# A change to a kernel

A Trainium2 kernel in raw Bass. Each change is traced through the code before it is run; then its result is given, and at the end why.

## The inputs

From the reference program:

~~~python
D_MODEL = 1024
BATCH = 1
SEQ = 256
DEPTH = 2
HEAD_DIM = 64
MIX_WIDTH = D_MODEL
MOBA_HEADS = 6
MLSTM_HEADS = 4
SWA_Q_HEADS = 6
SWA_KV_HEADS = 2
MOBA_WIDTH = MOBA_HEADS * HEAD_DIM
MLSTM_WIDTH = MLSTM_HEADS * HEAD_DIM
SWA_Q_WIDTH = SWA_Q_HEADS * HEAD_DIM
SWA_KV_WIDTH = SWA_KV_HEADS * HEAD_DIM
MOBA_BLOCK = 256
MOBA_TOPK = 3
MOBA_Q_CHUNK = 64
MLSTM_CHUNK = 64
CONV_WIDTH = 4
SWA_WINDOW = 128
ROPE_THETA = 10000.0
D_FF = 4 * D_MODEL
NORM_EPS = 1e-6
IN_SPLITS = (MOBA_WIDTH, MOBA_WIDTH, MOBA_WIDTH, SWA_Q_WIDTH, SWA_KV_WIDTH, SWA_KV_WIDTH, 2 * MLSTM_WIDTH, MLSTM_WIDTH, MLSTM_WIDTH, MLSTM_HEADS, MLSTM_HEADS)
IN_WIDTH = sum(IN_SPLITS)
GRID_W = 64
CTX_LEN = 256
N_Q_HEADS = 8
N_KV_HEADS = 2
GQA_GROUP = N_Q_HEADS // N_KV_HEADS
ATTN_WIDTH = N_Q_HEADS * HEAD_DIM
KV_WIDTH = N_KV_HEADS * HEAD_DIM
CONV_GROUPS = 4
CONV_WIDTH_2 = CONV_GROUPS * 64
CONV_K = 3
FOURIER_GROUPS = 4
FOURIER_GROUP_DIM = 64
N_BRANCHES = 3
D_FF_2 = 4 * D_MODEL
Q_BLOCK = 128
def setup_inputs(seed=0):
    out = dict(first_inputs(seed))
    for name, value in second_inputs(seed + 1).items():
        if name != "x":
            out[name + "_2"] = value
    return out
def setup_inputs(seed=0):
    import zlib
    import numpy as np
    out = dict(_drawn_inputs(seed))
    spreads = {}
    factors = {'conv_b': 4.109,
     'igate_b': 41.654,
     'mlstm_norm': 4.577,
     'moba_q_norm': 8.0,
     'moba_k_norm': 8.0,
     'swa_q_norm': 8.0,
     'swa_k_norm': 8.0,
     'swa_sinks': 3.645,
     'ctx_2': 8.0,
     'c_ctx_2': 3.045,
     'b_mod_2': 4.688,
     'g_norm1_2': 4.441,
     'g_norm2_2': 3.526,
     'g_q_2': 8.0,
     'g_k_2': 8.0}
    for name, (base, spread) in spreads.items():
        noise = np.random.default_rng([zlib.crc32(name.encode()), seed]).standard_normal(out[name].shape)
        drawn = base * np.exp(spread * noise) if base else spread * noise
        out[name] = __import__('jax').numpy.asarray(drawn.astype(out[name].dtype))
    for name, factor in factors.items():
        out[name] = (out[name] * factor).astype(out[name].dtype)
    return out
~~~

## The kernel

This version passes the check below. Parts that the changes do not touch are left out, as marked.

~~~python
from contextlib import ExitStack
from itertools import islice
import numpy as np
import concourse.bass as bass
from concourse import mybir
F32 = mybir.dt.float32
F32R = mybir.dt.float32r
ALU = mybir.AluOpType
ACT = mybir.ActivationFunctionType
AX_X = mybir.AxisListType.X
P = 128
D = 1024
KT = D // P
S = 256
# ... lines 15 to 25 left out
N_IN1 = C_GATE + 2 * ML_H
Z_LV = C_LQK
Z_LO = Z_LV + ML_H * DH
Z_GATE = Z_LO + ML_H * DH
ZW = Z_GATE + 2 * ML_H
NQK = 2 * MOBA_H + SWA_H + SWA_KV
NSL = NQK + SWA_KV
B_X3, B_F, B_Q, B_K, B_G = 0, 768, 1024, 1536, 1792
N_IN2 = B_G + 3 * D
QH, KVH = 8, 2
RAW_N, HL_N = 6, 4
CW = 2048
LOG = 264
SW = 8 * LOG
SPLIT_LEAD = 3
N1 = 11 + 4 + 32
GR1 = 10
ROWS_AFTER = 4
UC1 = 18
SRC1 = 4
GR2 = 11
MOD_K = 11
MERGE_BANK = (0, 1, 3, 4)
GATE_EVACS = (3, 3, 4, 6, 7, 8)
# ... lines 50 to 56 stand in the diff
class Slot:
    made = 0
    sets = 0
    around = 0
    def __init__(self, c, groups, step=1, around=False):
        self.around = Slot.around if around else None
        Slot.around += around
        self.c, self.here, self.step, self.n = c, groups > 0, step, 2 * groups
        self.g, self.groups = Slot.made, groups
        self.set = Slot.sets
        Slot.made += groups
        Slot.sets += self.here
        self.next = c + self.n
    def at(self, j):
        return self.c + self.step * j + (self.around is not None and j >= 2)
    def first_weights(self):
        return self.c + 2 if self.around is not None else self.next
    def uses(self):
        return 3 if self.around is not None else 1
class Layer:
    def __init__(self, l):
        c = LAYERS[-1].end if l else 0
        self.m_in = Slot(c, 2 * (l > 0), around=l > 0)
        self.c_in = self.m_in.next
        self.m_o = Slot(self.c_in + 11, 4)
        self.c_o = self.m_o.next
        self.c_mlp = self.c_o + 4
        self.end = self.c_mlp + 32
LAYERS = []
for _l in range(DEPTH):
    LAYERS.append(Layer(_l))
class Pass:
    def __init__(self, p):
        self.p, self.layer, self.stream = p, (0, 0, 1)[p], (1, 0, 0)[p]
        mini = p == 2
        self.mini = mini
        self.c = (PASSES[-1].end if p else LAYERS[-1].end) + mini
        self.m_in = Slot(self.c, 2 * mini)
        self.mod_bank = 2 if mini else 0
# ... lines 96 to 98 left out
        self.c_mlp = self.c_o + 4
        self.m_mlp = Slot(self.c_mlp + 1, not mini)
        self.end = self.c_mlp + 32 + self.m_mlp.n
        self.g = GR1 * DEPTH + GR2 * p + mini
        self.u = UC1 * DEPTH + UC2 * p
        self.t = 10 * DEPTH + 4 * p + 4 * mini
        self.src = SRC1 * DEPTH + p + mini
        self.norm = 2 * DEPTH + p + mini
        self.pow = 5 * DEPTH + 4 * p + 2 * mini
        self.mlp = DEPTH + p
        self.qk = p + mini
        self.att = 16 * p
    def ck(self, k):
        return self.c_in + k + min(max(k - MOD_K, 0), self.m_o.n)
    def step(self, t, n):
        return 16 * self.p + (4 * t + n if n < 4 else 4 + 2 * t + n if n < 6 else 6 + 2 * t + n)
    def tile(self, stage, t, b):
        return 10 * self.p + 4 * stage + 2 * t + b
    def turn_banks(self):
        return 6, 7, 1, 4 + self.u % 2
QT_BANK = (2, 3, 6, 6, 7, 5)
MT_BANK = (1, 0, 1)
TAIL_BANK = 4
C_AT = 6
PASSES = []
for _p in range(3):
    PASSES.append(Pass(_p))
assert Slot.made + sum(len(m) for m in OFF) == DEPTH * 12
class Half:
    def __init__(self, x, m, y):
        self.x, self.h = x, y % 4
# ... lines 130 to 142 stand in the diff
NTH = {c: i for i, c in enumerate(SPLITS)}
class Early:
    def __init__(self, q, mini):
        self.q, self.stream = q, 1 if mini else q.stream
        self.src, self.t, self.norm, self.pow = ((q.src - 1, q.t - 4, q.norm - 1, q.pow - 2) if mini else
                                                 (q.src, q.t, q.norm, q.pow))
EARLY = {DEPTH - 1: Early(PASSES[0], False), PASSES[0].mlp: Early(PASSES[1], False), PASSES[1].mlp: Early(PASSES[2], True)}
WITH_GATES = [k.m_in.first_weights() for k in LAYERS]
STEPS1 = 10
NORM_STEPS = [STEPS1 * l for l in range(DEPTH)]
K_ID, K_ONE, K_TRI = 0, 128, 256
K_M = 384
K_R1 = K_M + 512
K_R2 = K_R1 + 128
K_CL = K_R2 + 128
K_BD = K_CL + 2 * S
K_SEL = K_BD + 256
K_W = K_SEL + 32
def shape_constants():
    t = np.zeros((P, K_W), np.float32)
    i = np.arange(P)
    t[:, K_ID:K_ID + P] = np.eye(P)
    t[:, K_ONE:K_ONE + P] = 1.0
    t[:, K_TRI:K_TRI + P] = i[:, None] <= i[None, :]
# ... lines 167 to 196 left out
def build(nc, a, out):
    with ExitStack() as ctx:
# ... lines 199 to 211 left out
        X = sb("X", [P, NT, D])
# ... lines 213 to 258 left out
        RED = sb("RED", [P, NSUM, 16])
# ... lines 260 to 295 left out
        CTX = sb("CTX", [P, NT, D])
# ... lines 297 to 311 left out
        PS = ctx.enter_context(nc.psum_tensor("PS", [P, 8, 512], F32))
# ... lines 313 to 319 left out
        s_lo = sem("chunk_split_done")
        s_used = sem("chunk_used")
        s_gfree = sem("group_evacuated")
# ... lines 323 to 326 left out
        s_msum = sem("mod_sums_turned")
        s_modv = sem("mod_sums_copied")
# ... lines 329 to 408 left out
        s_scl = sem("norm_scales")
# ... lines 410 to 452 left out
        gates = nc.dram_tensor("gate_lines", (NG * len(PASSES), D), F32, kind="Internal").ap()
# ... lines 454 to 463 left out
        def halves(w, l, c):
            for h in range(2):
                yield tiled(w, l, 512 * h, 4, c, 512), 4, 512
        def mod_chunks(m):
            if m.here:
                for j in range(m.g, m.g + m.groups):
                    yield from halves(a["w_mod_2"], group_of(j) // 12, 512 * (group_of(j) % 12))
        def chunks1(l):
            w = a["w_in"]
            mods = mod_chunks(LAYERS[l].m_in)
# ... lines 474 to 478 left out
            yield from halves(w, l, 0)
            yield tiled(w, l, 0, KT, 512, 256), KT, 256
            for c in (768, 1280):
                yield from halves(w, l, c)
            yield tiled(w, l, 0, KT, C_LV, 256), KT, 256
            yield from mod_chunks(LAYERS[l].m_o)
            for c in (0, 512):
                yield from halves(a["w_out"], l, c)
# ... lines 487 to 489 left out
        def chunks2(q):
            w, l = a["w_in_2"], q.layer
            if q.mini:
# ... lines 493 to 499 left out
            yield from halves(w, l, B_Q)
# ... lines 501 to 510 left out
            for j in range(2):
                yield from halves(a["w_o_2"], l, 512 * j)
            chunks = mlp_chunks(a["w_ff1_2"], a["w_ff2_2"], l)
            yield next(chunks)
            yield from mod_chunks(q.m_mlp)
            yield from chunks
        LP = PASSES[-1]
# ... lines 518 to 546 left out
        def _(sp):
# ... lines 548 to 550 left out
                sp.dma_start(dst, src).then_inc(s_cst, 16)
            def small_parameters():
                const(PR0[64:72, :], a["c_2"].rearrange("l (k p) -> (l k) p", p=P))
                const(PR0[72:80, :], a["c_ctx_2"].rearrange("(k p) -> k p", p=P))
                const(PR0[80:112, :], a["conv_w"].rearrange("l j (k p) -> (l j k) p", p=P))
                const(PR0[112:120, :], a["conv_b"].rearrange("l (k p) -> (l k) p", p=P))
                const(PR1[0:96, :], a["b_mod_2"].rearrange("l (k p) -> (l k) p", p=P))
                const(PR1[96:108, :], a["w_conv_2"].rearrange("l j (k p) -> (l j k) p", p=P))
                sp.dma_start(IFB[:, :, 0:4], a["igate_b"].partition_broadcast(P)).then_inc(s_ifb, 16)
                sp.dma_start(IFB[:, :, 4:8], a["fgate_b"].partition_broadcast(P)).then_inc(s_ifb, 16)
            def load(c, src, kt, n):
                if c >= RAW_N:
                    sp.wait_ge(s_used, c - RAW_N + 1 + HL_N)
                dst = RAW[:, c % RAW_N, 0:kt * n].rearrange("p (a n) -> p a n", a=kt)
                sp.dma_start(dst, src).then_inc(s_raw[c % RAW_N], 16)
            n_row = [0]
            def rows(dst, src):
                sp.dma_start(dst, src.partition_broadcast(P)).then_inc(s_row, 16)
                n_row[0] += 1
            def parameter_rows():
                sp.dma_start(CT[:, K_M:K_W], a["constants"][:, K_M:K_W]).then_inc(s_row, 16)
                for i, name in enumerate(("moba_q_norm", "moba_k_norm", "swa_q_norm", "swa_k_norm")):
                    rows(GN[:, :, i, :], a[name])
                rows(MN[:, :, :], a["mlstm_norm"].rearrange("l h d -> l (h d)"))
# ... lines 575 to 581 stand in the diff
                if h:
                    sp.wait_ge(s_hl, 16 * h.mlp + 1)
                    if h.x >= WM_N:
                        sp.wait_ge(s_wmf, h.x - WM_N + 1)
                    sp.dma_start(WM[:, h.x % WM_N, :, :],
                                 tiled(a["w_mod_2"], h.group // 12, 256 * h.h, 2, 512 * (h.group % 12), 512)).then_inc(s_wm[h.x % WM_N], 16)
            for l in range(DEPTH):
                for k, (src, kt, n) in enumerate(chunks1(l)):
                    c = LAYERS[l].m_in.c + k
                    mod_half(c)
                    load(c, src, kt, n)
                    if c == 0:
                        small_parameters()
                    if c == ROWS_AFTER:
                        parameter_rows()
                        assert n_row[0] + 1 == N_ROWS
                    if c == LAYERS[-1].c_mlp:
                        sp.wait_ge(s_src, SRC1 * l + 3)
                        sp.wait_ge(s_mcol, LAYERS[l].m_o.set + 1)
                        sp.dma_start(CTX[:, :, :], a["ctx_2"][0].rearrange("(t p) d -> p t d", p=P)).then_inc(s_ctx, 16)
            def gate_to_dram(n, at):
                sp.wait_ge(s_gln, n + 1)
                sp.dma_start(gates[n].rearrange("(k p) -> k p", p=P), GROW[:, at, :]).then_inc(s_gd, 16)
            def gate_spread(n):
                sp.wait_ge(s_gd, 16 * n + 16)
                sp.dma_start(GTB[:, :], gates[n].partition_broadcast(P)).then_inc(s_gtb, 16)
            for q in PASSES:
                for k, (src, kt, n) in enumerate(chunks2(q)):
                    c = q.c - q.mini + k
# ... lines 611 to 619 left out
        def _(pool):
# ... lines 621 to 638 left out
            for q in PASSES:
                if q.mini:
                    rsqrt(q.pow - 2, 2)
                    rsqrt(q.pow - 1, 2)
                for j, width in enumerate((2 * KVH if q.mini else 2, 2 * (QH + KVH))):
# ... lines 644 to 647 left out
        def _(act):
# ... lines 649 to 720 left out
            def rows_out(m, bank, chunks=True):
                if m.here:
# ... lines 723 to 726 left out
                    cast(ROWS[:, :], PS[:, bank, :]).then_inc(s_mrow, 1)
# ... lines 728 to 764 left out
            for l in range(DEPTH):
                L = LAYERS[l]
                c0, g0, u0, t0, h0 = L.c_in, GR1 * l, UC1 * l, STEPS1 * l, 12 * l
# ... lines 768 to 776 left out
                else:
                    act.wait_ge(s_gfree, g0 + 1)
# ... lines 779 to 784 left out
                    act.wait_ge(s_gfree, g0 + 2)
# ... lines 786 to 797 left out
                for k in range(8):
# ... lines 799 to 813 left out
                    if k == 4:
                        copy_group(1, c0 + k, Z[:, :, 0:512], 512)
                        act.wait_ge(s_gfree, g0 + 4)
                        nc.scalar.activation(QK[:, :, 0:8, :].rearrange("p t h d -> p t (h d)"),
                                             Z[:, :, 0:512], ACT.Square).then_inc(s_sqa, 1)
                    if k == 5:
                        copy_group(0, c0 + k, Z[:, :, 512:768], 256)
                        act.wait_ge(s_gfree, g0 + 5)
                        nc.scalar.activation(QK[:, :, 8:12, :].rearrange("p t h d -> p t (h d)"),
                                             Z[:, :, 512:768], ACT.Square).then_inc(s_sq, 1)
                    if k == 6:
                        act.wait_ge(s_gfree, g0 + 3)
# ... lines 826 to 880 left out
                act.wait_ge(s_gfree, g0 + 7)
# ... lines 882 to 889 left out
                act.wait_ge(s_gfree, g0 + 8)
# ... lines 891 to 924 left out
                mlp(l, L.c_mlp, u0 + 2)
            def keys_out(qk, j, ctx, bank):
                act.wait_ge(s_qt2, j + 1)
                cast(KTB[:, :, S * ctx:S * ctx + S],
                     PS[:, bank, :].rearrange("p (a n) -> p a n", a=2)).then_inc(s_qc2, 1)
            def gate_diagonals(q):
                act.wait_ge(s_modv, 1)
# ... lines 932 to 941 left out
            def gate_line(q, n, bank, factor):
# ... lines 943 to 945 left out
                nc.scalar.activation(GROW[:, n, :], PS[0:8, bank, 0:P], ACT.Identity,
# ... lines 947 to 982 left out
            for q in PASSES:
                c0, g0, R = q.c_in, q.g, CTX if q.stream else X
# ... lines 985 to 1003 left out
                if q.mini:
# ... lines 1005 to 1016 left out
                if q.mini:
                    high(q.t, *norm_scale(q, 0, q.stream))
                if q.mini:
                    spare(q.m_in, 2)
                    spare(q.m_in, 3)
                rows_out(q.m_in, q.mod_bank, not q.mini)
                if q.mini:
# ... lines 1024 to 1026 left out
                qt0 = 3 * q.p + (1 if q.mini else 0)
                for k in range(19):
# ... lines 1029 to 1037 left out
                    if k == 0 and not q.mini:
# ... lines 1039 to 1042 left out
                    if k == 1 and q.mini:
# ... lines 1044 to 1048 left out
                    if k == 6:
                        copy_group(0, q.ck(k), ZN[:, :, N_K:1024], 256)
                        act.wait_ge(s_gfree, g0 + 3 + 2)
# ... lines 1052 to 1098 left out
                split(q.c_mlp)
                normed_high(q, 0, *norm_scale(q, 1, q.stream))
                tile_squares(q, 1, R)
                split(q.c_mlp + 1 + q.m_mlp.n)
                last_high(q, *norm_scale(q, 1, q.stream))
                gate_rows(q.p, (2, 3))
                split(q.c_mlp + 2 + q.m_mlp.n)
                mlp(q.mlp, q.c_mlp, q.u + 3, q.m_mlp)
            for half in range(2):
                cols = slice(512 * half, 512 * half + 512)
                if half:
                    act.wait_ge(s_lxa, DEPTH + len(PASSES))
# ... lines 1111 to 1118 left out
        def _(dve):
# ... lines 1120 to 1143 left out
            def low(n, scale=None, shift=None, steps=range(4)):
                first = n - steps[0] if n - steps[0] in NORM_STEPS else n
                for s in steps:
                    d, bank = 2 * s, norm_bank(first, s)
# ... lines 1148 to 1150 left out
                    full = PS[:, bank, :] if scale is None else TMP[:, s % 2, :]
                    full = full.rearrange("p (a n) -> p a n", a=2)
                    if scale is not None and shift is not None and vector_scales(s, shift):
                        for j in range(2):
                            last = ts(TMP[:, s % 2, 256 * j:256 * j + 256], PS[:, bank, 256 * j:256 * j + 256],
                                      scale(d + j), shift(d + j), ALU.mult, ALU.add)
                        link(last)
                    if scale is not None and shift is None:
                        for j in range(2):
                            last = stt(lo[:, j, :], PS[:, bank, 256 * j:256 * j + 256], scale(d + j), hi[:, j, :],
# ... lines 1161 to 1231 left out
            def mod_out(m, bank):
                if m.here:
                    dve.wait_ge(s_mcol, m.set + 1)
                    l, k = group_of(m.g) // 12, 4 * (group_of(m.g) % 12)
                    parts = PS[:, bank, :].rearrange("p (c b r) -> p c r b", c=4, b=4)
                    for j in range(m.groups):
                        last = nc.vector.tensor_reduce(MOD[:, l, k + 4 * j:k + 4 * j + 4, :],
                                                       parts[:, :, 2 * j:2 * j + 2, :], AX_X, ALU.add)
# ... lines 1240 to 1242 left out
                    tt(mod, mod, PAR[:, 128 + 48 * l + k:128 + 48 * l + k + n].unsqueeze(2).to_broadcast((P, n, 2)),
                       ALU.add).then_inc(s_modc, m.groups)
            def mod_half(q, at):
                h = HALF_AT.get((q, at))
                if not h:
                    return
                dve.wait_ge(s_wm[h.x % WM_N], 16 * (h.x // WM_N + 1))
                if h.x:
                    dve.wait_ge(s_wmf, h.x)
                for k in range(2):
                    for s in h.streams:
                        w, c = WM[:, h.x % WM_N, k, :], C32[:, 2 * h.h + k, C_AT + s:C_AT + s + 1]
                        if h.h == 0 and k == 0:
                            last = ts(ACC[:, s, :], w, c, None, ALU.mult)
                        else:
                            last = stt(ACC[:, s, :], w, c, ACC[:, s, :], ALU.mult, ALU.add)
                    if h.h == 3 or k == 0:
                        link(last)
                if h.h == 3:
                    for s in h.streams:
                        last = nc.vector.transpose(WM[:, h.x % WM_N, s, :], ACC[:, s, :])
                    link(last)
                    for s, at in zip(h.streams, h.sums()):
# ... lines 1266 to 1280 stand in the diff
                w = 1 if l and n else 2
                g = PAR[:, 32 + 16 * n + 8 * l:40 + 16 * n + 8 * l].unsqueeze(2).to_broadcast((P, KT, w))
                last = stt(SCL[:, l, n, :, 0:w], MOD[:, l, M_SC[n]:M_SC[n] + 8, 0:w], 1.0, g, ALU.add, ALU.mult)
                if n == 0:
                    last = ts(GQ2[:, l, 0, :], GQ2[:, l, 0, :], ISC, None, ALU.mult)
                last.then_inc(s_scl, 1)
                dve.wait_ge(s_scl, 2 * l + n + 1)
            def mlp(q, c, u, m, later=None):
                e = EARLY.get(q)
                for i in range(4):
                    for j in range(8):
                        if j < 4 and wide(i, j):
                            b = wide_banks(j)
                            dve.wait_ge(s_up, copies(q, i, j))
                            up = U2[:, j % 2, :].rearrange("p (a n) -> p a n", a=2)
                            tt(up, up, PS[:, b:b + 2, 256:512], ALU.add).then_inc(s_ufree, 1)
                        ahead(c + 8 * i + j + m.n)
                        if later and i == 1 and j == 0:
                            inverse_variance(*later)
                        if e and i == 2 and j == 4:
                            if e.stream:
                                norm_scales(e.q.layer, 0)
                            norm(e.norm, e.pow, CTX if e.stream else X)
                        if e and i == 3 and j == 5:
                            low(e.t, *scaled_by(e), steps=(0, 1))
                        if e and i == 3 and j > 5:
                            low(e.t + j - 4, *scaled_by(e), steps=(j - 4,))
                        if j < 4:
                            cols = 2 * (j % 2)
                            hid = HIDH[:, j // 2, cols:cols + 2, :].rearrange("p a n -> p (a n)")
                            dve.wait_ge(s_rl, 16 * q + 4 * i + j + 1)
                            if wide(i, j):
                                link(stt(U2[:, j % 2, :], U2[:, j % 2, :], 0.0, RL[:, j % 2, :], ALU.max, ALU.mult))
                            else:
                                stt(U2[:, j % 2, :], PS[:, 4 + (u + j) % 2, :], 0.0, RL[:, j % 2, :], ALU.max,
                                    ALU.mult).then_inc(s_ufree, 1)
                                dve.wait_ge(s_ufree, u + 4 * i + j + 1 + 2)
                            dve.wait_ge(s_hh, 16 * q + 4 * i + j + 1)
                            tt(HIDL[:, j // 2, cols:cols + 2, :].rearrange("p a n -> p (a n)"),
                               U2[:, j % 2, :], hid.bitcast(F32), ALU.subtract).then_inc(s_hl, 1)
                        if j > 3:
                            mod_half(q, 8 * i + j)
# ... lines 1323 to 1329 stand in the diff
                                                    ALU.mult, ALU.add, SSQ[:, 1, t:t + 1]))
                dve.wait_ge(summed, 1)
                stt(MS[:, t:t + 1], SSQ[:, 0, t:t + 1], EPS, SSQ[:, 1, t:t + 1], ALU.add, ALU.add).then_inc(mean, 1)
            for t, (rstd, normed) in enumerate(((s_rsf, s_srcf), (s_rs, s_src))):
                dve.wait_ge(rstd, 1)
                ts(YN[:, t, :], X[:, t, :], RS[:, t:t + 1], None, ALU.mult).then_inc(normed, 1)
            dve.wait_ge(s_hif, 1)
            tt(LO[:, 0, 0:4 * LOG], RAW[:, 0, 0:4 * LOG], HI[:, 0, 0:4 * LOG].bitcast(F32), ALU.subtract).then_inc(s_lof, 1)
            dve.wait_ge(s_hi, 1)
            tt(LO[:, 0, 4 * LOG:SW], RAW[:, 0, 4 * LOG:SW], HI[:, 0, 4 * LOG:SW].bitcast(F32),
               ALU.subtract).then_inc(s_lo, 1)
            low(0, lambda k: PAR[:, k:k + 1])
            for c in range(1, SPLIT_LEAD):
                split(c)
            for l in range(DEPTH):
                L = LAYERS[l]
                c0, g0, u0, t0, h0 = L.c_in, GR1 * l, UC1 * l, STEPS1 * l, 12 * l
                if l:
                    dve.wait_ge(s_rsf, l + 1)
                    ts(YN[:, 0, :], X[:, 0, :], RS[:, 0:1], None, ALU.mult).then_inc(s_srcf, 1)
                    dve.wait_ge(s_ss, 2 * l + 1)
                    stt(MS[:, 1:2], SSQ[:, 0, 1:2], EPS, SSQ[:, 1, 1:2], ALU.add, ALU.add).then_inc(s_ms, 1)
                    dve.wait_ge(s_rs, 5 * l + 1)
                    ts(YN[:, 1, :], X[:, 1, :], RS[:, 1:2], None, ALU.mult).then_inc(s_src, 1)
# ... lines 1354 to 1357 left out
                def parts(r):
# ... lines 1359 to 1365 left out
                def qk_squares(r):
                    q, z, n, _ = parts(r)
# ... lines 1368 to 1372 left out
                def qk_norm(r):
                    q, z, n, gains = parts(r)
# ... lines 1375 to 1389 left out
                def qk_sin(r):
                    q, z, n, _ = parts(r)
# ... lines 1392 to 1395 left out
                def qk_cos(r):
                    q, z, n, _ = parts(r)
# ... lines 1398 to 1410 left out
                def gates():
                    dve.wait_ge(s_gfree, g0 + 3)
# ... lines 1413 to 1597 left out
                mlp(l, L.c_mlp, u0 + 2, NO_SLOT, (2 * l + 1, 5 * l + 4))
                add_group(L.c_mlp + 30, 0, var=VAR)
                add_last(L.c_mlp + 31, l, var=VAR, norm_next=l < DEPTH - 1)
            norm_scales(0, 1)
# ... lines 1602 to 1683 left out
            for q in PASSES:
                c0, g0, R = q.c_in, q.g, CTX if q.stream else X
# ... lines 1686 to 1692 left out
                    for v in (v0, v0 + 1):
                        h, t = head_tile(v)
                        dve.wait_ge(s_x2, q.att + v + 1 + 2)
                        nc.vector.reciprocal(RN2[:, h, t:t + 1], SM2[:, h, t:t + 1]).then_inc(s_r2, 1)
                        if v >= 2:
                            turned_out(v - 2)
                def turned_out(v):
                    dve.wait_ge(s_t2, q.att + v + 1 + 2)
                    dve.wait_ge(s_o2, 8 * q.p + v // 2 + 1)
                    nc.vector.tensor_copy(PTS[:, v % 2, 0:n], PS[:, 6 + v % 2, 0:n]).then_inc(s_p2, 1)
                if q.mini:
                    ahead(q.c - 1)
                    norm(q.norm, q.pow - 1, R)
                    spare(q.m_in, 0, 1)
                    shifted_low(q.t, *norm_scale(q, 0, q.stream))
                    spare(q.m_in, 2)
                    head_squares(q, q.qk - 1, 8)
                    spare(q.m_in, 3)
                    head_norm(q, q.pow, 8, True)
                else:
                    spare(q.m_in, 0, 1, 2, 3)
                for k in range(19):
                    ahead(q.ck(k))
                    if k == MOD_K + q.m_o.n:
# ... lines 1717 to 1726 stand in the diff
                        tt(AL[:, 2:4, :], YF[:, :, :], AH[:, 2:4, :].bitcast(F32), ALU.subtract).then_inc(s_yl, 1)
                    if k == 3:
                        dve.wait_ge(s_ufree, q.u + 3 + 2)
                        link(tt(CXP[:, :, 1:1 + S], UB[:, 1, :, :], UB[:, 2, :, :], ALU.mult))
                        wc = lambda j, b: PAR[:, 224 + 6 * q.layer + 2 * j + b:225 + 6 * q.layer + 2 * j + b]
                        for b in range(2):
                            last = ts(YC[:, b, :], CXP[:, b, 0:S], wc(0, b), None, ALU.mult)
                        link(last)
                    if k in (4, 5):
                        for b in range(2):
                            last = stt(YC[:, b, :], CXP[:, b, k - 3:k - 3 + S], wc(k - 3, b), YC[:, b, :], ALU.mult,
                                       ALU.add)
                        link(last)
                        if k == 5:
                            tt(YC[:, :, :], YC[:, :, :], UB[:, 0, :, :], ALU.mult).then_inc(s_yc, 1)
                            dve.wait_ge(s_gfree, g0 + 1 + 2)
                            for e, op in enumerate((ALU.add, ALU.subtract)):
                                last = tt(SD[:, e, :], ZN[:, 0, N_F:N_Q], ZN[:, 1, N_F:N_Q], op)
                            last.then_inc(s_sd, 1)
                    if k == 7:
                        head_squares(q, q.qk, 0)
                        head_norm(q, q.pow + 1, 0, q.stream == 1)
                    if k == 8 and q.stream == 0:
                        qk = QK2[:, :, 0:10, :]
# ... lines 1751 to 1788 left out
                split(q.c_mlp)
# ... lines 1790 to 1794 left out
                split(q.c_mlp + 1 + q.m_mlp.n)
                split(q.c_mlp + 2 + q.m_mlp.n)
                mlp(q.mlp, q.c_mlp, q.u + 3, q.m_mlp)
                dve.wait_ge(s_gtc, q.p + 1)
                add_group(q.c_mlp + 30 + q.m_mlp.n, 0, R, GTB, g0 + 9)
                add_last(q.c_mlp + 31 + q.m_mlp.n, q.mlp, R, GTB, g0 + 10)
        @block.tensor
        def _(pe):
            mm = nc.tensor.matmul
            def idle_products(bank, *columns, at=K_M):
                for n in columns:
                    mm(PS[:, bank, 0:n], ONES, CT[:, at:at + n], start=True, stop=True)
# ... lines 1807 to 1824 left out
            def tile_by_tile(l, n, m, bank):
                if m.here:
                    for j in range(3):
                        mod_chunk(m, j, bank)
# ... lines 1829 to 1840 left out
                if m.here:
                    mod_chunk(m, 3, bank)
# ... lines 1843 to 1880 left out
            def tokens_out(c, bank, kt, n, ah, al, first, last, ts=None, tile=0, tiles=range(NT), half=False, apart=False, uses=1):
# ... lines 1882 to 1884 left out
                for t in tiles:
                    o = PS[:, bank + t, 0:n]
# ... lines 1887 to 1899 left out
            def feature_part(c, bank, q, ks, ts=None):
                hi, lo = slot(c, KT, 256)
                o = PS[:, bank, 256 * q:256 * q + 256]
# ... lines 1903 to 1919 left out
            def features_out(c, bank, ah, al, ts=None, tiles=None, uses=1):
                arrived(c)
                hi, lo = slot(c, KT, 256)
                for q in range(2):
                    o = PS[:, bank, 256 * q:256 * q + 256]
# ... lines 1925 to 1946 left out
            def group(g, c, n=512):
# ... lines 1948 to 1964 left out
            def mod_chunk(m, j, bank, signal=True):
                c, at = m.at(j), C_AT - 2 * (j // 2)
                pe.wait_ge(s_raw[c % RAW_N], 16 * (c // RAW_N + 1))
                for k in range(4):
                    last = mm(PS[32 * k:32 * k + 32, bank, :], C32[:, 4 * (j % 2) + k, at:at + 32],
# ... lines 1970 to 1974 left out
            def turn_rows(rows, bank):
                for k in range(4):
                    last = nc.tensor.transpose(PS[:, bank, 128 * k:128 * k + 128], rows[:, 128 * k:128 * k + 128], IDM)
                last.then_inc(s_mcol, 1)
            def mod_columns(m, bank, rows=ROWS):
                if m.here:
                    pe.wait_ge(s_mrow, m.set + 1)
                    turn_rows(rows, bank)
# ... lines 1983 to 1985 left out
            def mlp(q, c, u, m, ts, free=None, tiles=None):
# ... lines 1987 to 1989 left out
                for i in range(4):
# ... lines 1991 to 2002 left out
                    if i == 0 and q == PASSES[1].mlp:
                        pe.wait_ge(s_modv, 2)
# ... lines 2005 to 2015 left out
            for l in range(DEPTH):
                L = LAYERS[l]
                c0, g0, u0, t0, h0 = L.c_in, GR1 * l, UC1 * l, STEPS1 * l, 12 * l
                pe.wait_ge(s_ufree, u0 + 2)
                pe.wait_ge(s_gfree, g0 + 1)
                tile_by_tile(l, t0, L.m_in, 0)
                pe.wait_ge(s_gfree, g0 + 2)
# ... lines 2023 to 2126 left out
                pe.wait_ge(s_gfree, g0 + 3)
# ... lines 2128 to 2130 left out
                pe.wait_ge(s_gfree, g0 + 4)
                half_group(c0 + 6, 1, 0)
                half_group(c0 + 7, 1, 1)
                pe.wait_ge(s_gfree, g0 + 5)
# ... lines 2135 to 2146 left out
                pe.wait_ge(s_gfree, g0 + 6)
# ... lines 2148 to 2161 left out
                pe.wait_ge(s_gfree, g0 + 7)
# ... lines 2163 to 2175 left out
                pe.wait_ge(s_gfree, g0 + 8)
# ... lines 2177 to 2222 left out
                pe.wait_ge(s_modc, L.m_o.g + 4)
                half_group(L.c_o + 2, 1, 0)
                residual_turned(g0 + 9, t0 + 6, (0, 1))
                half_group(L.c_o + 3, 1, 1)
                mlp(l, L.c_mlp, u0 + 2, NO_SLOT, t0 + 6, g0 + 10)
            def turn_heads(n, steps):
                for j, (h, bank) in enumerate(steps):
                    pe.wait_ge(s_qc2, n + (2 if len(steps) == 1 else j + 1 if j < 2 else 2))
                    for k in range(2):
                        for t in range(NT):
                            last = nc.tensor.transpose(PS[:, bank, 256 * k + 128 * t:256 * k + 128 * t + 128],
                                                       QK2[:, t, h + 2 * k:h + 2 * k + 2, :].rearrange("p h d -> p (h d)"),
                                                       IDM)
                    last.then_inc(s_qt2, 1)
            def gate_rows(n, banks):
                pe.wait_ge(s_dgb, n + 1)
                for j in range(2):
                    last = mm(PS[:, banks[j], :], ONES, DGB[:, 4 * j:4 * j + 4, :].rearrange("p k n -> p (k n)"),
                              start=True, stop=True)
                last.then_inc(s_gt, 1)
            def gate_turned(q, n, bank):
                if q.layer:
                    pe.wait_ge(s_modv, 2)
                else:
# ... lines 2247 to 2253 stand in the diff
                              RED[:, a:b, :].rearrange("p s (c e) -> p e s c", e=4)[:, e, :, :], start=True, stop=True)
                last.then_inc(s_msum, 1)
            def merge_tile(q, t, n):
                b, half = divmod(n, 2)
                c, kt = q.ck((19, 19, 20, 20, 21, 22)[n]), 2 if b < 2 else 4
                arrived(c)
                hi, lo = slot(c, kt, D if b < 2 else 512)
                step = q.step(t, n)
                if step % 16 >= 4:
                    pe.wait_ge(s_mf, step - 4 + 1)
                elif step % 16 == 0:
                    pe.wait_ge(s_gfree, q.g + 9 + 2)
                elif step % 16 == 2:
                    pe.wait_ge(s_modc, q.m_o.g + q.m_o.groups)
                cols = slice(512 * half, 512 * half + 512) if b < 2 else slice(0, 512)
                for j in range(kt):
                    th, tl = (w[:, 2 * b + j, 128 * t:128 * t + 128] for w in (AH, AL))
                    o = PS[:, MERGE_BANK[step % 4], :]
                    mm(o, th, hi[:, j, cols], start=j == 0, stop=False)
                    mm(o, th, lo[:, j, cols], start=False, stop=False)
                    last = mm(o, tl, hi[:, j, cols], start=False, stop=j == kt - 1)
                last.then_inc(s_used if t and n in (1, 3, 4, 5) else s_bg, 1)
            def output_tile(q, t, half, h):
# ... lines 2277 to 2292 left out
                elif h:
# ... lines 2294 to 2302 left out
            def last_transposes(q):
                for g, bank in enumerate(q.turn_banks()):
                    if g < 2:
                        pe.wait_ge(s_tl, q.tile(1, 0, g) + 1)
                    for j in range(2):
                        last = nc.tensor.transpose(PS[:, bank, 128 * j:128 * j + 128],
                                                   YN[:, 1, 256 * g + 128 * j:256 * g + 128 * j + 128], IDM)
                    last.then_inc(s_tt, 1)
            for q in PASSES:
                c0, g0 = q.c_in, q.g
                qt0 = 3 * q.p + (1 if q.mini else 0)
# ... lines 2314 to 2320 left out
                        mm(PS[:, 4 + v % 2, 0:n], QT2[r:r + 64, h // 2, 128 * t:128 * t + 128],
                           KTB[r:r + 64, 0 if h // 4 == h % 2 else 1, 2 * S - n if q.stream else 0:2 * S],
                           start=True, stop=True).then_inc(s_s2, 1)
                def turn2(v0):
                    for v in (v0, v0 + 1):
                        pe.wait_ge(s_e2, q.att + v + 1)
                        pe.wait_ge(s_p2, q.att + v + 1)
                        for j in range(n // 128):
                            last = nc.tensor.transpose(PS[:, 6 + v % 2, 128 * j:128 * j + 128],
                                                       probs2(v, n)[:, 128 * j:128 * j + 128], IDM)
                        last.then_inc(s_t2, 1)
                def values2(v0):
                    m, t = divmod(v0 // 2, 2)
                    pe.wait_ge(s_p2, q.att + v0 + 2 + 2)
                    pe.wait_ge(s_oe2, 4 * q.p + m + 1)
                    for j in range(n // 128):
                        for e in range(2):
                            last = mm(PS[DH * e:DH * e + DH, 2, 128 * t:128 * t + 128],
                                      VB[:, j + 2 * q.stream, DH * (m // 2):DH * (m // 2) + DH],
                                      PTS[:, e, 128 * j:128 * j + 128], start=j == 0, stop=j == n // 128 - 1)
                    last.then_inc(s_o2, 1)
                if q.mini:
                    pe.wait_ge(s_gfree, g0 - 1 + 1)
                    tokens_out(q.c - 1, 0, KT, 256, AH, AL, True, True, q.t - 4)
# ... lines 2345 to 2353 stand in the diff
                                 uses=1 if k else q.m_in.uses())
                    if k == 1 and q.mini:
                        pe.wait_ge(s_qw2, q.qk)
# ... lines 2357 to 2365 stand in the diff
                    mod_done(q.m_in)
                for h in range(2):
                    half_group(c0 + 4 + h, 1, h)
                pe.wait_ge(s_gfree, g0 + 3)
                tokens_out(c0 + 6, 0, KT, 256, AH, AL, True, True)
                pe.wait_ge(s_sd, q.p + 1)
                for f in range(2):
                    for b in range(2):
                        for t in range(NT):
                            tab = CT[:, K_CL + S * f + P * t:K_CL + S * f + P * t + P]
# ... lines 2376 to 2381 stand in the diff
                    half_group(q.ck(k), 1 if k in (9, 10) else 0, (k - 7) % 2)
                    if k == MOD_K + q.m_o.n:
                        mod_columns(q.m_o, 3)
                    if k == 7:
                        pe.wait_ge(s_fac, q.p + 1)
                        for b in range(2):
                            for f in range(2):
                                last = mm(PS[:, 6, 256 * b:256 * b + 256], CT[:, K_BD + 128 * f:K_BD + 128 * f + 128],
                                          A12[:, f, b, :], start=f == 0, stop=f == 1)
                        last.then_inc(s_fy, 1)
                    if k == 10:
                        pe.wait_ge(s_qw2, q.qk + 1)
                        pe.wait_ge(s_fyc, q.p + 1)
                        pe.wait_ge(s_ufree, q.u + 3 + 2)
                        gate_turned(q, 0, 4)
                        turn_heads(qt0, ((0, 6), (4, 7), (8, 5)))
                    if k == 11:
                        pe.wait_ge(s_qc2, qt0 + 3 + 2)
                    if k >= 11:
                        v0 = pair_of(k)
                        scores2(v0)
                        if v0 >= 4:
                            values2(v0 - 4)
                    if MOD_K <= k < MOD_K + q.m_o.n:
                        j = k - MOD_K
                        if j == 0:
                            pe.wait_ge(s_gfree, g0 + 5 + 2)
# ... lines 2409 to 2420 left out
                    merge_tile(q, 1, m)
                pe.wait_ge(s_oe2, 4 * q.p + 4 + 1)
                pe.wait_ge(s_atl, q.p + 1)
                for m in (4, 5):
                    merge_tile(q, 0, m)
                merge_tile(q, 1, 4)
                pe.wait_ge(s_m2, 2 * q.p + 1)
                tile_transposes(q, 0, 0, M2)
                merge_tile(q, 1, 5)
                for h in range(2):
                    output_tile(q, 0, 0, h)
                pe.wait_ge(s_m2, 2 * q.p + 2)
                tile_transposes(q, 0, 1, M2)
                for h in range(2):
                    output_tile(q, 0, 1, h)
                for h in range(2):
                    output_tile(q, 1, 0, h)
                pe.wait_ge(s_nt, 2 * q.p + 1)
                tile_transposes(q, 1, 0, YN)
                for h in range(2):
                    output_tile(q, 1, 1, h)
                if q.m_mlp.here:
                    pe.wait_ge(s_mf, 16 * q.p + 13)
                    for j in range(2):
# ... lines 2445 to 2451 stand in the diff
                pe.wait_ge(s_nt, 2 * q.p + 2)
                last_transposes(q)
                pe.wait_ge(s_mf, 16 * q.p + 16)
                idle_products(4 + (q.u + 1) % 2, 512, 128)
                mlp(q.mlp, q.c_mlp, q.u + 3, q.m_mlp, None, tiles=q.tile(1, 1, 0))
N_CONST, N_ROWS = 10, 9
INPUTS = ["x", "ln1", "w_in", "conv_w", "conv_b", "igate_b", "fgate_b", "mlstm_norm", "moba_q_norm", "moba_k_norm",
          "swa_q_norm", "swa_k_norm", "swa_sinks", "w_out", "ln2", "w_up", "w_down", "c_2", "ctx_2", "c_ctx_2",
          "w_mod_2", "b_mod_2", "g_norm1_2", "g_norm2_2", "w_in_2", "w_conv_2", "g_q_2", "g_k_2", "w_conv_out_2",
          "w_four_out_2", "w_attn_out_2", "w_o_2", "w_ff1_2", "w_ff2_2"]
def kernel(**inputs):
    import concourse.bacc as bacc
    from concourse.bass_utils import run_bass_kernel_spmd
    nc = bacc.Bacc("TRN2", target_bir_lowering=False, num_devices=1)
    arrays, args = {}, {}
    for name in INPUTS:
        v = np.ascontiguousarray(inputs[name])
        arrays[f"in_{name}"] = v
        args[name] = nc.dram_tensor(f"in_{name}", v.shape, mybir.dt.from_np(v.dtype), kind="ExternalInput").ap()
    table = shape_constants()
    arrays["constants"] = table
    args["constants"] = nc.dram_tensor("constants", table.shape, F32, kind="ExternalInput").ap()
    out = nc.dram_tensor("out", (1, S, D), F32, kind="ExternalOutput").ap()
    build(nc, args, out)
    return run_bass_kernel_spmd(nc, [arrays], core_ids=[0]).results[0]["out"]
~~~

## The check

Each version is built for the chip and then run in the instruction-level simulator with its race detector on. The run must end, and the outputs must be finite and agree with the reference within bounds. A version can fail by a data race, a semaphore race, a deadlock, NaN or inf, wrong values, a read of memory that it has not written, or a refusal by the build. The simulator fills memory that was never written with NaN and refuses most reads of bytes that still belong to an earlier tile. The race detector takes semaphore waits and drains, with what follows from them, as order. Queue order serves between TensorE's matmuls and transposes, except in the row-tile case below; on another engine it does not order a compute instruction's write after an earlier compute instruction's read, whatever the distance. It also counts as data races, when nothing orders them, two engines on one PSUM bank and 32-partition quadrant, reads included; two matmuls from different row tiles of one tiling mode into one bank and quadrant; and two Pool instructions in which different Q7 cores both read or both write the same 16 partitions, the cores being counted from each operand's start partition. A wait on an engine's compute instruction covers its earlier compute instructions. Most reads of SBUF or PSUM bytes last written under another tensor's name are refused, padding included.

## Change 1, to the kernel above

~~~diff
--- before.py
+++ after.py
@@ -50,7 +50,8 @@
 UC2 = 19
 N_F, N_Q, N_K, N_V = 0, 256, 768, 896
 M_SH, M_SC, M_GT = (0, 24), (8, 32), (16, 40)
-OFF = ((10, (0, 1)), (11, (0, 1)), (12, (0, 1)), (13, (0, 1))), ((16, (0,)), (17, (0,)), (18, (0,))), ((19, (0,)), (20, (0,)), (21, (0,)))
+OFF = (((10, (0, 1)), (11, (0, 1)), (12, (0, 1))), ((13, (0, 1)), (16, (0,)), (17, (0,))),
+       ((18, (0,)), (19, (0,)), (20, (0,))), ((21, (0,)),))
 WM_N, WM_LEAD = 3, 3
 def group_of(n):
     return n if n < 10 else n + 4 if n < 12 else n + 10
@@ -130,13 +131,15 @@
         self.group, self.streams = OFF[m][y // 4]
         self.mlp, self.at = m, 8 * (y // 4) + 4 + y % 4
     def sums(self):
-        return [self.group + (2 * s - 10 if self.group < 12 else -8 + 8 * s if self.group < 14 else -10) for s in self.streams]
+        g = self.group
+        return [g - 10 + 2 * s if g < 12 else g - 8 + 7 * s if g < 14 else g - 10 if g < 21 else 13 for s in self.streams]
 HALVES = []
 for _m, _groups in enumerate(OFF):
     for _y in range(4 * len(_groups)):
         HALVES.append(Half(len(HALVES), _m, _y))
 HALF_AT = {(_h.mlp, _h.at): _h for _h in HALVES}
-NSUM, NSUM0 = 14, 4
+NSUM = 14
+SUMS = (0, 8, 0, 4), (1, 36, 4, 13), (2, 40, 13, 14)
 NO_SLOT = Slot(0, 0)
 MOD_AT = frozenset(m.at(j) for k in LAYERS + PASSES for m in ((k.m_in, k.m_o) if k in LAYERS else (k.m_in, k.m_o, k.m_mlp)) for j in range(m.n))
 SPLITS = [c for c in range(PASSES[-1].end) if c not in MOD_AT]
@@ -575,7 +578,7 @@
                 rows(SK[:, :, :], a["swa_sinks"])
                 for i, name in enumerate(("g_q_2", "g_k_2")):
                     rows(GQ2[:, :, i, :], a[name])
-            firsts = [L.c_mlp for L in LAYERS] + [PASSES[0].c_mlp + PASSES[0].m_mlp.n]
+            firsts = [L.c_mlp for L in LAYERS] + [q.c_mlp + q.m_mlp.n for q in PASSES]
             half_before = {firsts[h.mlp] + h.at + WM_LEAD: h for h in HALVES}
             def mod_half(c):
                 h = half_before.get(c)
@@ -1266,15 +1269,15 @@
                         last = nc.vector.tensor_reduce(RED[:, at, :], WM[:, h.x % WM_N, s, :].rearrange("p (c q) -> p c q", q=32),
                                                        AX_X, ALU.add)
                 last.then_inc(s_wmf, 1)
-            def mod_sums(l, bank, parts):
-                dve.wait_ge(s_msum, l + 1)
+            def mod_sums(i, bank, l, parts):
+                dve.wait_ge(s_msum, i + 1)
                 for at, n, k, s in parts:
                     last = tt(MOD[:, l, k:k + 4 * n, s], PS[:, bank, S + 4 * at:S + 4 * at + 4 * n],
                               PAR[:, 128 + 48 * l + k:128 + 48 * l + k + 4 * n], ALU.add)
                 last.then_inc(s_modv, 1)
             def norm_scales(l, n):
                 if l:
-                    dve.wait_ge(s_modv, 2)
+                    dve.wait_ge(s_modv, n + 2)
                     dve.wait_ge(s_modc, 12)
                 else:
                     dve.wait_ge(s_modc, 4 + 6 * n)
@@ -1323,7 +1326,7 @@
                         if i == 0 and j == 1:
                             mod_out(m, 0)
                         if i == 0 and j == 1 and q == PASSES[1].mlp:
-                            mod_sums(1, 1, ((0, 2, 0, 0), (2, 6, 16, 0), (8, 2, 0, 1)))
+                            mod_sums(1, 1, 1, ((0, 2, 0, 0), (2, 5, 16, 0), (7, 2, 0, 1)))
             for t, (summed, mean) in enumerate(((s_ssf, s_msf), (s_ss, s_ms))):
                 dve.wait_ge(s_xin[t], 16)
                 link(nc.vector.tensor_tensor_reduce(YN[:, t, 512:D], X[:, t, 512:D], X[:, t, 512:D], 1.0 / D, 0.0,
@@ -1717,10 +1720,11 @@
                         mod_out(q.m_o, 3)
                     if k == 0:
                         mod_out(q.m_in, q.mod_bank)
-                        if q.p == 0:
-                            mod_sums(0, 0, ((0, 2, 40, 0), (2, 2, 40, 1)))
-                        if q.mini:
-                            norm_scales(1, 1)
+                    if k == 4 and q.p == 0:
+                        mod_sums(0, 0, 0, ((0, 2, 40, 0), (2, 2, 40, 1)))
+                    if k == 4 and q.mini:
+                        mod_sums(2, 0, 1, ((0, 1, 36, 0),))
+                        norm_scales(1, 1)
                     if k == 18:
                         dve.wait_ge(s_yh, q.p + 1)
                         tt(AL[:, 0:2, :], YC[:, :, :], AH[:, 0:2, :].bitcast(F32), ALU.subtract)
@@ -2247,7 +2251,7 @@
                     pe.wait_ge(s_modc, 6)
                 nc.tensor.transpose(PS[0:8, bank, 0:P], MOD[:, q.layer, M_GT[n]:M_GT[n] + 8, q.stream],
                                     IDM).then_inc(s_gk, 1)
-            def mod_sums_turned(bank, halves, a, b):
+            def mod_sums_turned(bank, i, halves, a, b):
                 pe.wait_ge(s_wmf, halves)
                 for e in range(4):
                     last = mm(PS[32 * e:32 * e + 32, bank, S:S + 4 * (b - a)], CT[:, K_SEL:K_SEL + 32],
@@ -2345,9 +2349,6 @@
                 ts = q.t
                 if q.mini:
                     four_banks(q)
-                elif q.p == 0:
-                    pe.wait_ge(s_gfree, g0 + 1)
-                    mod_sums_turned(0, 8, 0, NSUM0)
                 for k in range(3):
                     pe.wait_ge(s_ufree, q.u + k + 1)
                     features_out(c0 + k if k else q.m_in.first_weights(), 4 + (q.u + k) % 2, AH, AL, None if k else ts,
@@ -2357,9 +2358,9 @@
                         turn_heads(qt0 - 1, ((8, 6),))
                     if k == 0:
                         mod_columns(q.m_in, q.mod_bank)
-                if q.p == 0:
-                    pe.wait_ge(s_modv, 1)
                 pe.wait_ge(s_gfree, g0 + 1)
+                if q.p != 1:
+                    mod_sums_turned(0, *SUMS[q.p])
                 tokens_out(c0 + 3, 0, KT, 256, AH, AL, True, True)
                 pe.wait_ge(s_gfree, g0 + 2)
                 if q.mini:
@@ -2376,6 +2377,8 @@
                             last = mm(PS[:, 6 + f, 256 * b + 128 * t:256 * b + 128 * t + 128],
                                       SD[:, t, 128 * b:128 * b + 128], tab, start=True, stop=True)
                 last.then_inc(s_fa, 1)
+                if q.p != 1:
+                    pe.wait_ge(s_modv, q.p + 1)
                 for k in range(7, 19):
                     if k % 2:
                         pe.wait_ge(s_gfree, g0 + GATE_EVACS[(k - 7) // 2] + 2)
@@ -2445,7 +2448,7 @@
                         mod_chunk(q.m_mlp, j, 0, False)
                 pe.wait_ge(s_mf, 16 * q.p + 15)
                 if q.p == 1:
-                    mod_sums_turned(1, len(HALVES), NSUM0, NSUM)
+                    mod_sums_turned(1, *SUMS[1])
                 gate_rows(q.p, (2, 3))
                 if q.mini:
                     idle_products(1, 512, 512)
~~~

### Trace

1. The hunks in order.
- `OFF`: three tuples become four; the mod groups done on VectorE move between MLPs 0 to 3.
- `sums()`, `NSUM0`, `SUMS`: new rows of `RED`, with per-pass tuples (i, halves, a, b).
- `firsts`: now covers all three passes; SP loads of `WM`.
- `mod_sums(i, bank, l, parts)`: waits `s_msum`, reads PS[:, bank, 256..], writes `MOD`, raises `s_modv`.
- `norm_scales`: waits `s_modv` n + 2 in layer 1.
- The `mod_sums` in PASSES[1]'s MLP: 5 groups at column 16 instead of 6.
- DVE pass loop: `mod_sums` for p = 0 moves from k == 0 to k == 4; the mini pass gains one at k == 4, bank 0.
- `mod_sums_turned`: one more argument, `i`.
- PE pass start: the early call is removed, and with it a repeat of `s_gfree` g0 + 1.
- Before `tokens_out(c0 + 3, 0, ...)`: the wait on `s_modv` 1 goes and the sums' matmuls come in.
- After the `s_fa` matmuls: `pe.wait_ge(s_modv, q.p + 1)`.
- Pass 1 end: uses `SUMS[1]`.

2. Group counts. `OFF` holds 3 + 3 + 3 + 1 = 10 groups, as 4 + 3 + 3 did, and the assert needs Slot.made 14 + 10 = 24. It holds. Halves are 12, 12, 12, 4, so indices 36 to 39 belong to MLP 3, which is PASSES[1].mlp (DEPTH + 1).

3. `RED` rows. Groups 10, 11 give 0, 1 and 2, 3. Groups 12, 13 give 4, 5 and 11, 12. Groups 16 to 20 give 6 to 10. Group 21 gives 13. All 14 rows occur once. `SUMS[1]` reads 4:13: relative 0, 1 are columns 0 to 7 of stream 0; 2 to 6 are columns 16 to 35; 7, 8 are stream 1. That matches (0,2,0,0), (2,5,16,0), (7,2,0,1). `SUMS[2]` reads row 13, group 21, column 4·9 = 36, matching (0,1,36,0). Values are placed correctly.

4. Could PE read `RED` too early? Pass 0 needs 8 halves (groups 10, 11), all in MLP 0. Pass 1's call needs 36, all in MLPs 0 to 2, finished before PASSES[1]'s MLP. Pass 2 needs 40, raised in MLP 3 at i = 0. Row 13 and rows 4:13 are disjoint bytes. Closed.

5. The loads for MLP 3: half 36 has at = 4, issued before chunk firsts[3] + 7, behind `s_hl` 49, which is the first low half of MLP 3. Half 39 waits `s_wmf` 37, raised after half 36. No cycle appears. The `mod_half` call in SP's pass loop lies in left-out lines.

6. `norm_scales(1, 0)` runs at i = 2, j = 4 of MLP 3 and needs `s_modv` 2, raised at i = 0, j = 1. `norm_scales(1, 1)` needs 3, raised by the `mod_sums(2, ...)` immediately before it. Both close.

7. Bank 0 in pass 0. PE's order is now: `s_gfree` g0 + 1; the sums into PS[:, 0, 256:272]; `tokens_out(c0 + 3, 0, ...)` with `o = PS[:, bank + t, 0:n]`, so bank 0 columns 0:256 for t = 0; `s_gfree` g0 + 2; two `half_group` calls; `s_gfree` g0 + 3; `tokens_out(c0 + 6, 0, ...)`, bank 0 again; `s_sd`; the Fourier products; only then `s_modv` 1. Do the bytes of the sums survive? The matmuls write columns 0:256, and by the Trainium skill's PSUM page `first_mm` clears bits, not data. The values survive until DVE reads them.

8. Is the DVE read kept off bank 0 while PE writes there? The page says that a collision goes by bank and 32-partition quadrant, disjoint columns included. First, against `tokens_out(c0 + 3)`: DVE reads after `ahead(q.ck(4))`. The start splits chunks 0, 1, 2, then each `ahead` goes three further, so k = 4 splits c0 + 7. With `HL_N = 4` this reuses the slot of c0 + 3, so the product on c0 + 3 should be finished. The split body is left out, but this ordering is plausible.

9. Second, against `tokens_out(c0 + 6, 0, ...)`. Before it PE needs chunk c0 + 6, split by `ahead` at DVE k = 3, and `s_gfree` g0 + 3. That count is the evacuation of group 0: DVE itself waits for g0 + 1 + 2 at k == 5 before reading `ZN[:, 0, N_F:N_Q]`, and no evacuation stands in DVE's iterations 0 to 4, so another engine makes it. Nothing in that evacuation needs the `mod_sums` read. Even if c0 + 6 were split at k = 4, `ahead` comes before `mod_sums` in that iteration.

10. Does something else order the pair? `s_sd` is raised at DVE k == 5, after the read, but PE waits for it after `tokens_out(c0 + 6)`. The new `s_modv` wait stands later still. In the other direction, DVE's waits at k == 4 before the read are `s_msum` 1 and the split of c0 + 7; neither needs the product on c0 + 6. So DVE reading PS[:, 0, 256:272] and PE writing PS[:, 0, 0:256] have no order either way, on all four quadrants. The old code had `pe.wait_ge(s_modv, 1)` before any later bank 0 matmul.

11. The mini pass has the same pair: sums in bank 0, `tokens_out(c0 + 6, 0, ...)`, and `mod_sums(2, 0, 1, ...)` at k == 4, with `s_modv` 3 awaited after it. Only p = 1 is free of it.

12. A possible deadlock: ACT's `gate_diagonals` waits `s_modv` 1, now raised four iterations later. Where ACT calls it lies in left-out lines, so nothing is concluded from it.

13. Weighing: index arithmetic, `RED` rows and counts close. The fault that printed lines show is the bank 0 conflict between DVE's `mod_sums` at k == 4 and PE's `tokens_out(c0 + 6)`, met first in pass 0. It stands on missing semaphore order, so timing does not remove it. The forecast is a data race on a PSUM bank.

Verdict before the run: it fails with a data race (chance of passing: 10 in 100).

### Result

The version failed with a data race.

~~~text
PsumBankConflict: PSUM bank conflict (core 0): PE WRITE(PS) and the earlier DVE READ(PS) both use PSUM bank 0, partitions 0-31, and nothing orders them: the earlier instruction is DVE instruction #730 and engine PE is only synchronized with DVE instructions through #724.
Prior Instruction I-4675 : DVE TensorTensor out=[dt.float32@MOD_62_set+81:[[192, 128], [2, 8]]] in=[dt.float32@PS_set+264:[[4096, 128], [1, 8]], dt.float32@PAR_61_set+168:[[256, 128], [1, 8]]] op=AluOpType.add  update:S[mod_sums_copied]++1
Current Instruction I-10313 :  PE Matmult wait:S[chunk_split_done]>=101 out=[dt.float32@PS_set:[[4096, 128], [1, 256]]] in=[dt.float32r@HI_50_set:[[8448, 128], [1, 256]], dt.float32r@AHL_53_set:[[4096, 128], [1, 128]]] start_tensor_calc=True stop_tensor_calc=False tile_size=(128, 128) tile_position=(0, 0) 
~~~

## Trying a fix

Steps 9 and 10 found it. DVE #730 is the second add of `mod_sums(0, 0, 0, ...)`; PE's write waiting for `chunk_split_done` 101 is `tokens_out(c0 + 6, 0, ...)`. The `s_modv` wait must precede that product, in the mini pass too.

~~~diff
--- before.py
+++ after.py
@@ -2369,4 +2369,6 @@
                     half_group(c0 + 4 + h, 1, h)
                 pe.wait_ge(s_gfree, g0 + 3)
+                if q.p != 1:
+                    pe.wait_ge(s_modv, q.p + 1)
                 tokens_out(c0 + 6, 0, KT, 256, AH, AL, True, True)
                 pe.wait_ge(s_sd, q.p + 1)
@@ -2378,6 +2380,4 @@
                                       SD[:, t, 128 * b:128 * b + 128], tab, start=True, stop=True)
                 last.then_inc(s_fa, 1)
-                if q.p != 1:
-                    pe.wait_ge(s_modv, q.p + 1)
                 for k in range(7, 19):
                     if k % 2:
~~~

PE now waits for the reads before the product on `c0 + 6` writes bank 0, with counts 1 and 3. In pass 0 the run had already reached DVE's read before the product on `c0 + 6`, so the earlier wait should not deadlock there. The mini pass has the same shape: its read needs the split of `c0 + 7`, whose slot the product on `c0 + 3` frees. The left-out loads and splits around MLP 3 and the mini pass remain the risk. Chance of passing: 83 in 100.

The patched version passed the check.

The run confirms that the patched version passes, mini pass included; it was not run on a chip. The patch cures the fault and keeps the later reads. It gives up any overlap of them with `tokens_out(c0 + 6, 0, ...)`. The Fourier products already waited for `s_sd`, which DVE raises at k == 5, after the reads. "must precede that product" is too strong: sums in another, free bank would also avoid the pair. The forecast's slot claim rests on the left-out split body. Neither hunk was tested alone.

## Why change 1 failed

The deciding rule, stated by the check and by the Trainium skill's PSUM page, is that two engines conflict by bank and 32-partition quadrant, even at disjoint columns. Before the change, `pe.wait_ge(s_modv, 1)` stood ahead of TensorE's first bank 0 product after the sums.

A chip can be harmed too: the page says overlapping accesses raise `PSUM_COLLISION` and colliding reads mostly return wrong data. Whether they would overlap in time was not tested.

The trace in hindsight. The forecast of a data race was right. Steps 9 and 10 decided it and hold: neither `s_gfree` g0 + 3 nor `s_sd` holds the product behind the read.

Step 8 rested on the left-out bodies of `ahead` and the split, and steps 5 and 12 left doubts at left-out lines. For the check, the pass of the patched version settles all three.

Step 11's pair in the mini pass was not reached by the failing run. In the patched version the same wait, with value 3, precedes that product.

To carry over. When a PSUM read by VectorE or ScalarE is moved later, list every access by another engine to that bank and quadrant, TensorE's writes and other engines' reads included, between the producing matmul and the wait on the read's semaphore, and find what orders each one before or after the read. Between two engines, disjoint columns give no protection within one bank and quadrant.
